# A change to a kernel

A Trainium2 kernel in Tile. Each change is traced through the code before it is run; then its result is given, and at the end why.

## The inputs

From the reference program:

~~~python
D_MODEL = 1024
BATCH = 1
SEQ = 512
DEPTH = 2
EXPAND = 2
D_MIX = EXPAND * D_MODEL
D_CONV = D_MIX // 2
D_RET = D_MIX - D_CONV
CONV_GROUPS = 8
CONV_K = 3
RET_HEADS = 8
RET_HEAD_DIM = D_RET // RET_HEADS
CHUNK = 128
ROPE_BASE = 10000.0
NORM_EPS = 1e-6
IN_COLS = 4 * D_CONV + 4 * D_RET
N_META = 16
EPS = 1e-6
SSD_D_INNER = 2 * D_MODEL
SSD_HEAD_DIM = 64
SSD_HEADS = SSD_D_INNER // SSD_HEAD_DIM
SSD_GROUPS = 8
SSD_HPG = SSD_HEADS // SSD_GROUPS
SSD_STATE = 128
SSD_CONV = 4
SSD_CHUNK = 128
SSD_CONV_DIM = SSD_D_INNER + 2 * SSD_GROUPS * SSD_STATE
SSD_IN_DIM = SSD_D_INNER + SSD_CONV_DIM + SSD_HEADS
MLA_HEADS = 16
MLA_NOPE = 64
MLA_ROPE = 32
MLA_V = 64
MLA_QK = MLA_NOPE + MLA_ROPE
MLA_Q_RANK = 384
MLA_KV_RANK = 256
MLA_IN_DIM = MLA_Q_RANK + MLA_KV_RANK + MLA_ROPE
ROPE_THETA = 10000.0
ATTN_BLOCK = 128
D_FF = 4 * D_MODEL
N_SSD_LAYERS = (DEPTH + 1) // 2
N_MLA_LAYERS = DEPTH // 2
_drawn_inputs = setup_inputs
def setup_inputs(seed=0):
    out = dict(first_inputs(seed))
    for name, value in second_inputs(seed + 1).items():
        if name != "x":
            out[name + "_2"] = value
    return out
def setup_inputs(seed=0):
    import zlib
    import numpy as np
    out = dict(_drawn_inputs(seed))
    spreads = {}
    factors = {'ln_mix_2': 3.541,
     'ln_mlp_2': 3.41,
     'ssd_conv_b_2': 3.505,
     'ssd_norm_2': 5.149,
     'mla_q_a_norm_2': 8.0,
     'mla_kv_a_norm_2': 8.0,
     'mla_q_norm_2': 8.0,
     'mla_k_norm_2': 8.0,
     'ssd_d_2': 4.262}
    for name, (base, spread) in spreads.items():
        noise = np.random.default_rng([zlib.crc32(name.encode()), seed]).standard_normal(out[name].shape)
        drawn = base * np.exp(spread * noise) if base else spread * noise
        out[name] = __import__('jax').numpy.asarray(drawn.astype(out[name].dtype))
    for name, factor in factors.items():
        out[name] = (out[name] * factor).astype(out[name].dtype)
    return out
~~~

## The kernel

This version passes the check below. Parts that the changes do not touch are left out, as marked.

~~~python
import math
from contextlib import ExitStack
import numpy as np
import concourse.bass as bass
import concourse.tile as tile
from concourse import mybir
F32 = mybir.dt.float32
F32R = mybir.dt.float32r
I32 = mybir.dt.int32
BF16 = mybir.dt.bfloat16
AF = mybir.ActivationFunctionType
ALU = mybir.AluOpType
PSUM = bass.MemoryType.PSUM
P = 128
D = 1024
SEQ = 512
META = 16
T2 = SEQ + META
HW = T2 // 2
EPS = 1e-6
RET_HEADS = 8
CAST = 2
NRING = 9
MAGIC = 12582912.0
TWO_PI = 2.0 * math.pi
class Stream:
    def __init__(self, tc, pool):
        self.nc = tc.nc
        self.pool = pool
        self.plan = []
        self.done = []
        self.pos = 0
    def add(self, key, loads, kt, cols, perm=None, rcols=None):
        self.plan.append((key, loads, kt, cols, perm, rcols or cols))
    def _emit(self, i):
        nc = self.nc
        key, loads, kt, cols, perm, rcols = self.plan[i]
        hi = self.pool.tile([P, 2048], F32R, tag="whi", name=f"whi{i}", bufs=2)
        lo = self.pool.tile([P, 2048], F32R, tag="wlo", name=f"wlo{i}", bufs=2)
        raw = self.pool.tile([P, 2048], F32, tag="wraw", name=f"wraw{i}", bufs=2)
# ... lines 41 to 59 left out
        self.done.append((hv, lv))
    def next(self, key):
        i = self.pos
        assert self.plan[i][0] == key, (self.plan[i][0], key)
        while len(self.done) <= min(i + 1, len(self.plan) - 1):
            self._emit(len(self.done))
        self.pos += 1
        r = self.done[i]
        self.done[i] = None
        return r
def build(ctx, tc, a, stop=None):
    nc = tc.nc
    V = nc.vector
    out = a["out"]
    cp = ctx.enter_context(tc.tile_pool(name="cp", bufs=1))
    wp = ctx.enter_context(tc.tile_pool(name="wp", bufs=2))
    xp = ctx.enter_context(tc.tile_pool(name="xp", bufs=1))
    ring = ctx.enter_context(tc.tile_pool(name="ring", bufs=1))
    psum = ctx.enter_context(tc.tile_pool(name="psum", bufs=1, space=PSUM))
    ws = Stream(tc, wp)
# ... lines 80 to 106 left out
    def plan_mlp(i):
        up, dn = a["mlp_w_up_2"][i], a["mlp_w_down_2"][i]
        for f in range(4):
            for q in range(4):
                c0 = 1024 * f + 256 * q
                ws.add(("up", i, f, q), [(0, up[:, c0 : c0 + 256])], 8, 256)
            for q in range(4):
                ws.add(("dn", i, f, q), [(0, dn[1024 * f : 1024 * f + 1024, 256 * q : 256 * q + 256])], 8, 256)
    plan_mlp(0)
    mw_in, mw_q, mw_kv, mw_out = (a[n][0] for n in ("mla_w_in_2", "mla_w_q_b_2", "mla_w_kv_b_2", "mla_w_out_2"))
    for q in range(2):
        ws.add(("mi", q), [(0, mw_in[:, 256 * q : 256 * q + 256])], 8, 256)
    def perm_i(d, r):
        hv = [(d[:, :, 0:128], r[:, :, 0:128])]
        for i in range(2):
            hv += [(d[:, :, 128 + 32 * i : 144 + 32 * i], r[:, :, 144:160]),
                   (d[:, :, 144 + 32 * i : 160 + 32 * i], r[:, :, 128:144]),
                   (d[:, :, 192 + 32 * i : 224 + 32 * i], r[:, :, 128:160])]
        return hv
    def perm_q(d, r):
        d = d.rearrange("p k (h c) -> p k h c", h=4)
        r = r.rearrange("p k (h c) -> p k h c", h=4)
        return [(d[:, :, :, 0:96], r), (d[:, :, :, 96:112], r[:, :, :, 80:96]),
                (d[:, :, :, 112:128], r[:, :, :, 64:80])]
    def perm_kv(d, r):
        r = r.rearrange("p k (h c) -> p k h c", h=4)
        return [(d[:, :, 256 * i : 256 * i + 256].rearrange("p k (h c) -> p k h c", h=4),
                 r[:, :, :, 64 * i : 64 * i + 64]) for i in range(2)]
    ws.add(("mi", 2), [(0, mw_in[:, 512:672])], 8, 256, perm_i, 160)
    for b in range(4):
        ws.add(("qb", b), [(0, mw_q[:, 384 * b : 384 * b + 384])], 3, 512, perm_q, 384)
        ws.add(("kvb", b), [(0, mw_kv[:, 512 * b : 512 * b + 512])], 2, 512, perm_kv, 512)
    for q in range(4):
        ws.add(("mo", q), [(0, mw_out[:, 256 * q : 256 * q + 256])], 8, 256)
    plan_mlp(1)
    PB = [psum.tile([P, 2, 512], F32, name=f"pb{i}") for i in range(4)]
    BANK = [PB[i // 2][:, i % 2] for i in range(8)]
    turn = [0, 0]
    def acc():
        turn[0] += 1
        return BANK[(turn[0] - 1) % 4]
    def acc2():
        turn[1] += 1
        return PB[(turn[1] - 1) % 2]
    ident = cp.tile([P, P], F32, name="ident")
    nc.scalar.dma_start(ident, a["c_ident"])
    ones = cp.tile([P, P], F32, name="ones")
    V.memset(ones, 1.0)
    eps = cp.tile([P, 1], F32, name="eps")
    V.memset(eps, EPS)
    tri = cp.tile([P, P], F32, name="tri")
    cols = cp.tile([P, 4], F32, name="cols")
    Rx = cp.tile([P, T2], F32, name="Rx")
    vec = cp.tile([P, 3 * P], F32, name="vec")
    xres = cp.tile([P, 8, T2], F32, name="xres")
    V_PRE, V_POST, V_CW, V_LNM, V_LNF = 0, 16, 32, 80, 96
    V_SCW, V_SCB, V_SNG, V_QA, V_KVA = 128, 256, 288, 304, 307
    class Operand:
        def __init__(self, name):
            self.t = [[xp.tile([P, 4, T2], F32R, tag=f"x{q}{i}", name=f"x{q}{i}_{name}") for i in range(2)]
                      for q in "hl"]
        def __call__(self, q, k, cs):
            return self.t[q][k // 4][:, k % 4, cs]
    def gcol(base, i):
        return vec[:, base + i : base + i + 1]
    def prep(X, k, cs, g, src=None):
        src = xres[:, k, cs] if src is None else src
        nc.scalar.activation(X(0, k, cs), src, AF.Identity, scale=g)
        V.scalar_tensor_tensor(X(1, k, cs), src, g, X(0, k, cs).bitcast(F32), ALU.mult, ALU.subtract)
    def mm3(outs, w, wsl, x, nk):
        for k in range(nk):
            for wq, xq in ((0, 0), (0, 1), (1, 0)):
                for ps, cs in outs:
                    nc.tensor.matmul(ps, w[wq][:, k, wsl], x(xq, k, cs), start=(k == 0 and wq + xq == 0),
                                     stop=(k == nk - 1 and wq == 1))
    def mm3t(ps, w, csl, x, ts_, nk):
        for k in range(nk):
            for xq, wq in ((0, 0), (0, 1), (1, 0)):
                nc.tensor.matmul(ps, x(xq, k, ts_), w[wq][:, k, csl], start=(k == 0 and wq + xq == 0),
                                 stop=(k == nk - 1 and xq == 1))
    def mixop(mix):
        return lambda q, k, cs: mix[k][q][:, cs]
    def rsqrt_small(y, m, t):
        V.tensor_scalar(y.bitcast(I32), m.bitcast(I32), -0.5, 1597463007.0, ALU.mult, ALU.add)
        for _ in range(3):
            V.tensor_tensor(t, y, y, ALU.mult)
            V.scalar_tensor_tensor(t, t, -0.5, m, ALU.mult, ALU.mult)
            V.scalar_tensor_tensor(y, t, 1.5, y, ALU.add, ALU.mult)
    def mix_tile(name):
        h = ring.tile([P, T2], F32R, tag="mixh", name=f"mh_{name}", bufs=NRING)
        l = ring.tile([P, T2], F32R, tag="mixl", name=f"ml_{name}", bufs=NRING)
        return h, l
    def split(dst, src, cs):
        h, l = dst
        nc.scalar.copy(h[:, cs], src)
        V.tensor_tensor(l[:, cs], src, h[:, cs].bitcast(F32), ALU.subtract)
    def sq_acc(mk, dst, k, src, name):
        if k == 0:
            nc.scalar.activation(dst, src, AF.Square)
        else:
            v = mk(name)[:, : src.shape[-1]]
            nc.scalar.activation(v, src, AF.Square)
            nc.gpsimd.tensor_tensor(dst, dst, v, ALU.add)
    def rstd(dst, sums, n, bank):
        ps = bank[:, : sums.shape[-1]]
        nc.tensor.matmul(ps, ones, sums, start=True, stop=True)
        nc.scalar.activation(dst, ps, AF.Sqrt, bias=eps, scale=1.0 / n)
        V.reciprocal(dst, dst)
    def halves(t):
        return t.rearrange("p (h c) -> p h c", h=2)
    CS = QS = slice(META, T2)
    HS = (slice(0, HW), slice(HW, T2))
    PARTS = ((0, 256), (256, 512))
    FULL = ((0, 512),)
    MS = slice(0, SEQ)
    HI, LO = slice(64, P), slice(0, 64)
    with ExitStack() as c1:
        bp = c1.enter_context(tc.tile_pool(name="bp", bufs=1))
        def tmp(name, bufs=8):
            return bp.tile([P, 512], F32, tag="tmp", name=name, bufs=bufs)
        def sqt(name):
            return bp.tile([P, 512], F32, tag="sqt", name=name, bufs=2)
        C0, C1, D0, D1 = BANK[4:]
        R = bp.tile([P, SEQ], F32, name="R")
        RR = CR = bp.tile([P, SEQ], F32, name="CR")
        SR = bp.tile([P, SEQ], F32, name="SR")
        Rt = bp.tile([P, 4], F32, name="Rt")
        sums = bp.tile([P, SEQ], F32, name="sums1")
        oS = bp.tile([P, 8, SEQ], F32, name="oS")
# ... lines 236 to 239 left out
        vrow = bp.tile([P, 512], F32, tag="pt0", name="vrow", bufs=1)
# ... lines 241 to 256 left out
        X = Operand("l0")
# ... lines 258 to 264 left out
        def late_vectors():
# ... lines 266 to 268 left out
            mt = bp.tile([P, 4, 256], F32, tag="v", name="mt", bufs=2).rearrange("p a b -> p (a b)")
# ... lines 270 to 280 left out
        def rotary_tables():
            pos = bp.tile([P, SEQ], I32, tag="tmp", name="pos", bufs=8)
# ... lines 283 to 332 left out
            nc.sync.dma_start(rot[1], sn)
        def dense(key, x, parts=None, off=META):
            w = ws.next(key)
            res = []
            for o0, o1 in (parts or FULL):
                for n in range(2):
                    ps = acc()[:, : o1 - o0]
                    mm3([(ps, slice(off + o0, off + o1))], w, slice(P * n, P * n + P), x, 8)
                    res.append((n, o0, o1, ps))
            return res
        for l in range(2):
# ... lines 344 to 392 left out
            for p in range(4):
                qk = []
                for nm in ("q", "k"):
                    for n, _, _, ps in dense((l, nm, p), X):
                        t1 = bp.tile([P, 512], F32, tag=f"rt{nm}", name=f"{nm}r{l}{p}{n}", bufs=2)
# ... lines 398 to 404 left out
                v = bp.tile([P, 4, 256], F32, tag="v", name=f"v{l}{p}", bufs=2)
# ... lines 406 to 415 left out
                ss = bp.tile([P, 24], F32, tag="ss", name=f"ss{l}{p}", bufs=2)
                for n in range(2):
# ... lines 418 to 422 left out
                    for j in range(4):
# ... lines 424 to 426 left out
                        t = bp.tile([P, wd], F32, tag=f"pt{j}", name=f"pt{l}{h}{j}", bufs=1)
# ... lines 428 to 482 left out
            X = Xn
            if stop == f"b1_{l}":
                dump(nc, a, xres, ident, BANK, bp)
                return
    def dense2(w, n, x, nk, late=False):
        ps = acc2()
        outs = [(ps[:, i, :HW], HS[i]) for i in range(2)]
        for o in ([outs] if not late else [[outs[0]], [outs[1]]]):
            mm3(o, w, slice(P * n, P * n + P), x, nk)
        return ps[:, :, :HW]
    def rstd2(dst, sm, n, banks):
        for i in range(2):
            rstd(dst[:, HS[i]], sm[:, HS[i]], n, banks[i])
    with ExitStack() as c2:
        sp = c2.enter_context(tc.tile_pool(name="sp", bufs=1))
        def tmp(name, tag="u", bufs=3):
            return sp.tile([P, T2], F32, tag=tag, name=name, bufs=bufs)
        CH = [(0, META)] + [(META + P * c, P) for c in range(4)]
        small = {n: sp.tile([P, 5, 32], F32, name=n) for n in ("dt", "acs", "wd", "cdec")}
# ... lines 502 to 504 left out
        dcol = sp.tile([P, 16], F32, name="dcol")
# ... lines 506 to 509 left out
        dtb = sp.tile([32, 1], F32, name="dtb")
        nc.gpsimd.dma_start(dtb, a["ssd_dt_bias_2"].rearrange("o h -> h o"))
        ea = sp.tile([P, 32], F32, name="ea")
        nc.gpsimd.dma_start(ea, a["ssd_a_log_2"].partition_broadcast(P))
        nc.scalar.activation(ea, ea, AF.Exp)
        def conv_silu(ps, j, tag, name):
            u = tmp(f"u{name}")
            nc.scalar.copy(halves(u), ps)
            t = sp.tile([P, T2], F32, tag=tag, name=name, bufs=2)
            wc = [gcol(V_SCW, 32 * q + j) for q in range(4)]
            nc.scalar.activation(halves(t), ps, AF.Identity, scale=wc[3], bias=gcol(V_SCB, j))
            for q in (2, 1, 0):
                d = 3 - q
                V.scalar_tensor_tensor(t[:, d:], u[:, : T2 - d], wc[q], t[:, d:], ALU.mult, ALU.add)
            nc.scalar.activation(u, t, AF.Tanh)
            V.scalar_tensor_tensor(t, u, 1.0, t, ALU.add, ALU.mult)
            return t
# ... lines 527 to 590 left out
        for g in range(8):
# ... lines 592 to 613 left out
            for c, (t0, W) in enumerate(CH):
# ... lines 615 to 619 left out
                ab = sp.tile([P, 4, P], F32, tag="ab", name=f"ab{nm}", bufs=2)
# ... lines 621 to 627 left out
                cb = sp.tile([P, P], F32, tag="cb", name=f"cb{nm}", bufs=2)
                V.tensor_tensor(cb[:W, :W], ctr[:W, :W], tri[:W, :W], ALU.mult)
                M = sp.tile([P, 4, P], F32, tag="M", name=f"M{nm}", bufs=2)
# ... lines 631 to 635 left out
                xd = sp.tile([P, 4, 64], F32, tag="xd", name=f"xd{nm}", bufs=2)
                xt = ctr[:W, P : 3 * P].rearrange("p (h e) -> p h e", h=4)
                V.tensor_tensor(xd[:W], xt, dt[:W, c, hs].unsqueeze(2).to_broadcast([W, 4, 64]), ALU.mult)
                if c > 0:
                    eb = sp.tile([P, 4, P], F32, tag="eb", name=f"eb{nm}", bufs=2)
                    nc.gpsimd.dma_start(eb, eacD[hs, ts_].partition_broadcast(P))
                    V.tensor_tensor(eb, eb, Cs[:, ts_].unsqueeze(1).to_broadcast([P, 4, P]), ALU.mult)
                for n in range(2):
                    for i in range(2):
                        h = 2 * n + i
                        o = y[n][64 * i : 64 * i + 64, t0 - y0 : t0 - y0 + W]
                        nc.tensor.matmul(o, xd[:W, h], M[:W, h, :W], start=True, stop=(c == 0))
                        if c > 0:
                            nc.tensor.matmul(o, prev[:, h], eb[:, h], start=False, stop=True)
                if c < 4:
                    xw = sp.tile([P, 4, 64], F32, tag="xw", name=f"xw{nm}", bufs=2)
                    V.tensor_tensor(xw[:W], xt, wd[:W, c, hs].unsqueeze(2).to_broadcast([W, 4, 64]), ALU.mult)
                    Bt = sp.tile([P, P], F32, tag="Bt", name=f"Bt{nm}", bufs=2)
                    nc.scalar.copy(Bt[:W], ctr[:W, 3 * P :])
                    st = D1
                    nc.tensor.matmul(st[:, :256], Bt[:W], xw[:W].rearrange("p h e -> p (h e)"), start=True, stop=True)
                    stv = st[:, :256].rearrange("p (h e) -> p h e", h=4)
                    nx = sp.tile([P, 4, 64], F32, tag="prev", name=f"pv{nm}", bufs=2)
                    if c == 0:
                        nc.scalar.copy(nx, stv)
                    else:
                        V.tensor_tensor(nx, prev, cdec[:, c, hs].unsqueeze(2).to_broadcast([P, 4, 64]), ALU.mult)
                        V.tensor_tensor(nx, stv, nx, ALU.add)
                    prev = nx
                if c in (2, 4):
                    ys = slice(y0, t0 + W)
                    for n in range(2):
                        V.scalar_tensor_tensor(gz[n][:, ys], xs[n][:, ys], dcol[:, 2 * g + n : 2 * g + n + 1],
                                               y[n][:, : t0 + W - y0], ALU.mult, ALU.add)
                        V.tensor_tensor(gz[n][:, ys], gz[n][:, ys], sz[n][:, ys], ALU.mult)
            sqs = []
            rb = tmp(f"rb{g}", "rb", 1)
            if g < 7:
# ... lines 674 to 683 left out
                rs, rm, rt_ = (sp.tile([48, 11], F32, tag=f"rs{i}", name=f"rs{g}{i}", bufs=2) for i in range(3))
# ... lines 685 to 691 left out
                nc.gpsimd.dma_start(rb, d2.rearrange("a b -> (a b)").partition_broadcast(P))
            else:
                bs = [C0, C1]
                for n in range(2):
# ... lines 696 to 701 left out
                    V.reciprocal(rb[:, HS[i]], rb[:, HS[i]])
            for n in range(2):
                V.scalar_tensor_tensor(gz[n], gz[n], gcol(V_SNG, 2 * g + n), rb, ALU.mult, ALU.mult)
                m = mix_tile(f"s{g}{n}")
                split(m, gz[n], slice(0, T2))
                mix.append(m)
        Xn, sums = out_pass(1, mix)
        X = Xn
        rstd2(Rx, sums, D, (C0, C1))
        if stop == "ssd":
            dump(nc, a, xres, ident, BANK, sp)
            return
    with ExitStack() as c3:
        mp = c3.enter_context(tc.tile_pool(name="mp", bufs=1))
        R2 = mp.tile([P, T2], F32, name="R2")
        V.tensor_tensor(R2, Rx, Rx, ALU.mult)
        sums = mp.tile([P, T2], F32, name="sums2")
        def tmp(name):
            return mp.tile([P, T2], F32, tag="r", name=name, bufs=3)
        for f in range(4):
            mix = []
            for q in range(4):
                w = ws.next(("up", 0, f, q))
                for n in range(2):
                    nm = f"{f}{q}{n}"
                    ps = dense2(w, n, X, 8)
                    r = tmp(f"r{nm}")
                    nc.scalar.activation(halves(r), ps, AF.Relu)
                    t = mp.tile([P, T2], F32, tag="t", name=f"t{nm}", bufs=3)
                    V.tensor_tensor(t, r, R2, ALU.mult)
                    V.tensor_tensor(t, t, r, ALU.mult)
                    m = mix_tile(f"u{nm}")
                    split(m, t, slice(0, T2))
                    mix.append(m)
            if f == 3:
                Xn = Operand("a")
            for q in range(4):
                w = ws.next(("dn", 0, f, q))
                for n in range(2):
                    k = 2 * q + n
                    ps = dense2(w, n, mixop(mix), 8)
                    xk = halves(xres[:, k])
                    V.tensor_tensor(xk, ps, xk, ALU.add)
                    if f == 3:
                        prep(Xn, k, slice(0, T2), gcol(V_LNM, 8 + k))
                        sq_acc(tmp, sums, k, xres[:, k], f"msq{k}")
        X = Xn
        rstd2(Rx, sums, D, BANK[4:6])
        if stop == "mlp1":
            dump(nc, a, xres, ident, BANK, mp)
            return
    with ExitStack() as c4:
        ap = c4.enter_context(tc.tile_pool(name="ap", bufs=1))
        def tmp(name, tag="tmp", bufs=4):
            return ap.tile([P, T2], F32, tag=tag, name=name, bufs=bufs)
        cyc = {"acc": [0, BANK[0:2]], "pt": [0, BANK[2:4]], "S": [0, BANK[4:7]]}
        def bank(kind):
            c = cyc[kind]
            c[0] += 1
            return c[1][(c[0] - 1) % len(c[1])]
        mneg = ap.tile([P, P], BF16, name="mneg")
        idb = ap.tile([P, P], BF16, name="idb")
        V.tensor_copy(idb, ident)
        mf = tmp("mf")
        V.tensor_scalar(mf[:, :P], tri, 1.0e30, -1.0e30, ALU.mult, ALU.add)
        mtp = bank("pt")
        nc.tensor.transpose(mtp[:, :P], mf[:, :P], ident)
        V.tensor_copy(mneg, mtp[:, :P])
        sel = ap.tile([P, 24], F32, name="sel")
        nc.sync.dma_start(sel, a["c_sel"])
        gsel = tmp("gsel")
        nc.sync.dma_start(gsel[:96, : 4 * P], a["c_gsel"])
        gr = ap.tile([96, 2], F32, name="gr")
        nc.sync.dma_start(gr[:, 0:1], a["mla_q_norm_2"].rearrange("o h -> h o"))
        nc.sync.dma_start(gr[:, 1:2], a["mla_k_norm_2"].rearrange("o h -> h o"))
        V.tensor_scalar(gr[:, 0:1], gr[:, 0:1], 96.0 ** -0.5, None, ALU.mult)
        gps = bank("pt")
        for i in range(4):
            nc.tensor.matmul(gps[:, 2 * i : 2 * i + 2], gsel[:96, P * i : P * i + P], gr, start=True, stop=True)
        gc = ap.tile([P, 8], F32, name="gc")
        V.tensor_copy(gc, gps[:, :8])
        tq = ap.tile([P, SEQ], F32, name="tq")
        tkc, tks = tmp("tkc"), tmp("tks")
        nc.sync.dma_start(tq[HI], a["c_rope"][0, :, META:])
        nc.sync.dma_start(tkc[HI], a["c_rope"][1])
        nc.sync.dma_start(tks[HI], a["c_rope"][2])
        V.tensor_scalar(tq[HI], tq[HI], gc[HI, 2:3], None, ALU.mult)
        V.tensor_scalar(tkc[HI], tkc[HI], gc[HI, 5:6], None, ALU.mult)
        V.tensor_scalar(tks[HI], tks[HI], gc[HI, 7:8], None, ALU.mult)
        V.tensor_tensor(tkc[HI], tkc[HI], Rx[HI], ALU.mult)
        V.tensor_tensor(tks[HI], tks[HI], Rx[HI], ALU.mult)
        lat = [ap.tile([P, T2], F32, tag="lat", name=f"lat{t}", bufs=3) for t in range(5)]
        def latent(t0, n, gb):
            sm = tmp(f"lsm{t0}", "lsm", 1)
            for i in range(n):
                t = t0 + i
                ps = mdense(t)
                V.tensor_tensor(halves(lat[t]), ps, halves(Rx), ALU.mult)
                sq_acc(tmp, sm, i, lat[t], f"lsq{t}")
            Rl = tmp(f"lR{t0}", "lR", 1)
            rstd2(Rl, sm, 128 * n, BANK[4:6])
            res = []
            for i in range(n):
                l_ = lat[t0 + i]
                V.tensor_tensor(l_, l_, Rl, ALU.mult)
                h_, lo_ = mix_tile(f"lat{t0}{i}")
                nc.scalar.activation(h_, l_, AF.Identity, scale=gcol(gb, i))
                V.scalar_tensor_tensor(lo_, l_, gcol(gb, i), h_.bitcast(F32), ALU.mult, ALU.subtract)
                res.append((h_, lo_))
            return res
        mw = [None]
        def mdense(t):
            if t % 2 == 0:
                mw[0] = ws.next(("mi", t // 2))
            return dense2(mw[0], t % 2, X, 8)
        qlat = latent(0, 3, V_QA)
        kvlat = latent(3, 2, V_KVA)
        ps = mdense(5)
        kps = ap.tile([P, T2], F32, name="kps")
        V.memset(kps, 0.0)
        kr = ap.tile([P, T2], F32, name="kr")
        krt = tmp("krt")
        V.tensor_tensor(halves(kps)[:32], ps[:32], halves(Rx)[:32], ALU.mult)
        V.tensor_tensor(halves(kr)[HI], ps[HI], halves(tkc)[HI], ALU.mult)
        V.tensor_tensor(halves(krt)[HI], ps[LO], halves(tks)[HI], ALU.mult)
        nc.scalar.activation(kps[:32], kps[:32], AF.Square)
        V.tensor_tensor(kr[HI], kr[HI], krt[HI], ALU.add)
        def project(b):
            w = ws.next(("qb", b))
            Qh = xp.tile([P, 4, T2], F32, tag=f"xh{b % 2}", name=f"Q{b}")
            Kh = xp.tile([P, 4, T2], F32, tag=f"xl{b % 2}", name=f"K{b}")
            sqs = []
            for h in range(4):
                ps = bank("acc")
                mm3([(ps, QS)], w, slice(P * h, P * h + P), mixop(qlat), 3)
                nc.scalar.activation(Qh[LO, h, :SEQ], ps[LO], AF.Identity, scale=gc[LO, 0:1])
                V.tensor_tensor(Qh[HI, h, :SEQ], ps[HI], tq[HI], ALU.mult)
                s = tmp(f"qs{b}{h}")
                nc.scalar.activation(s[:, :SEQ], ps, AF.Square)
                sqs.append(s)
            rp = bank("acc")
            for h in range(4):
                nc.tensor.matmul(rp[:4], sel[:, 4 * h : 4 * h + 4], sqs[h][:, :SEQ], start=(h == 0), stop=(h == 3))
            row = ap.tile([4, T2], F32, tag="row", name=f"qrow{b}", bufs=2)
            nc.scalar.copy(row[:, :SEQ], rp[:4])
            tp = bank("acc")
            for i in range(4):
                nc.tensor.transpose(tp[:, 4 * i : 4 * i + 4], row[:, P * i : P * i + P], ident[:4, :4])
            rq = ap.tile([P, 4, 4], F32, tag="rq", name=f"rq{b}", bufs=2)
            rqf = rq.rearrange("p i h -> p (i h)")
            rt_ = ap.tile([P, 32], F32, tag="rqt", name=f"rqt{b}", bufs=2)
            V.tensor_scalar(rt_[:, :16], tp[:, :16], 1.0 / 96.0, EPS, ALU.mult, ALU.add)
            rsqrt_small(rqf, rt_[:, :16], rt_[:, 16:])
            w = ws.next(("kvb", b))
            sqs = []
            for j in range(2):
                s = tmp(f"ks{b}{j}")
                for i in range(2):
                    ps = bank("acc")
                    mm3([(ps[:, :HW], HS[i])], w, slice(P * j, P * j + P), mixop(kvlat), 2)
                    for e, r in enumerate((LO, HI)):
                        nc.scalar.activation(Kh[LO, 2 * j + e, HS[i]], ps[r, :HW], AF.Identity, scale=gc[r, 1:2])
                    nc.scalar.activation(s[:, HS[i]], ps[:, :HW], AF.Square)
                sqs.append(s)
            row = ap.tile([4, T2], F32, tag="row", name=f"krow{b}", bufs=2)
            for i in range(2):
                rp = bank("acc")
                for j, s in enumerate(sqs + [kps]):
                    nc.tensor.matmul(rp[:4, :HW], sel[:, 16 + 4 * j : 20 + 4 * j] if j < 2 else ones[:, :4],
                                     s[:, HS[i]], start=(j == 0), stop=(j == 2))
                nc.scalar.copy(row[:, HS[i]], rp[:4, :HW])
            d1 = tc.dram_tile([4, T2], F32, name=f"kd{b}")
            d2 = tc.dram_tile([4, T2], F32, name=f"ke{b}")
            rs, rm, rt_ = (ap.tile([64, 33], F32, tag=f"rs{i}", name=f"krs{b}{i}", bufs=1) for i in range(3))
            nc.sync.dma_start(d1, row)
            nc.sync.dma_start(rm, d1.rearrange("h (a b) -> (h a) b", b=33))
            V.tensor_scalar(rm, rm, 1.0 / 96.0, EPS, ALU.mult, ALU.add)
            rsqrt_small(rs, rm, rt_)
            nc.sync.dma_start(d2.rearrange("h (a b) -> (h a) b", b=33), rs)
            for h in range(4):
                rb = tmp(f"kR{b}{h}", "kR", 2)
                nc.sync.dma_start(rb, d2[h].partition_broadcast(P))
                V.tensor_tensor(Kh[LO, h], Kh[LO, h], rb[LO], ALU.mult)
                V.tensor_tensor(Kh[HI, h], kr[HI], rb[HI], ALU.mult)
            v = ap.tile([P, 5, 256], F32, tag="v", name=f"v{b}", bufs=2)
            for c in range(5):
                c0 = 0 if c == 0 else META + P * (c - 1)
                o = bank("acc")[:, :256]
                mm3t(o, w, slice(256, 512), mixop(kvlat), slice(c0, c0 + P), 2)
                nc.scalar.copy(v[:, c], o)
            return Qh, Kh, v, rq
        mix = []
        p0s = []
        for i in range(2):
            t = ap.tile([P, SEQ], F32, name=f"p0{i}")
            V.memset(t, 0.0)
            p0s.append(t)
        def attend(b, Qh, Kh, v, rq):
            for hp in range(2):
                op = BANK[7]
                for e in range(2):
                    h = 2 * hp + e
                    p0 = p0s[e]
                    for i in range(4):
                        nm = f"{b}{h}{i}"
                        L = META + P * (i + 1)
                        n = P * (i + 1)
                        cs_ = [(0, L)] if L <= 512 else [(0, HW), (HW, T2)]
                        st = ap.tile([P, 8], F32, tag="st", name=f"st{nm}", bufs=4)
                        r_ = rq[:, i, h : h + 1]
                        sps = []
                        for j, (c0, c1_) in enumerate(cs_):
                            sp_ = bank("S")[:, : c1_ - c0]
                            nc.tensor.matmul(sp_, Qh[:, h, P * i : P * i + P], Kh[:, h, c0:c1_], start=True, stop=(c1_ < L))
                            if c1_ == L:
                                nc.tensor.matmul(sp_[:, L - c0 - P :], idb, mneg, start=False, stop=True)
                            V.tensor_reduce(st[:, j : j + 1], sp_, mybir.AxisListType.X, ALU.max, negate=True)
                            sps.append(sp_)
                        if len(cs_) == 2:
                            V.tensor_tensor(st[:, 0:1], st[:, 0:1], st[:, 1:2], ALU.min)
                        V.tensor_tensor(st[:, 0:1], st[:, 0:1], r_, ALU.mult)
                        p = ap.tile([P, T2], F32, tag="p", name=f"p{nm}", bufs=3)
                        for j, (c0, c1_) in enumerate(cs_):
                            nc.scalar.activation(p[:, c0:c1_], sps[j], AF.Exp, bias=st[:, 0:1], scale=r_,
                                                 accum_out=st[:, 4 + j : 5 + j])
                        if len(cs_) == 2:
                            V.tensor_tensor(st[:, 4:5], st[:, 4:5], st[:, 5:6], ALU.add)
                        V.reciprocal(st[:, 2:3], st[:, 4:5])
                        V.tensor_scalar(p[:, :L], p[:, :L], st[:, 2:3], None, ALU.mult)
                        pt = ap.tile([P, SEQ], F32, tag="pT", name=f"pT{nm}", bufs=2)
                        pst = bank("pt")
                        if i < 3:
                            nc.tensor.transpose(pst[:META, n : n + P], p[:, :META], ident)
                        for c in range(i + 1):
                            nc.tensor.transpose(pst[:, P * c : P * c + P], p[:, META + P * c : META + P * c + P], ident)
                        if i % 2 == 0:
                            nc.scalar.copy(pt[:, :n], pst[:, :n])
                        else:
                            V.tensor_copy(pt[:, :n], pst[:, :n])
                        ps0 = pst[:META, n : n + P] if i < 3 else None
                        if i == 3:
                            ps0 = bank("pt")[:META, :P]
                            nc.tensor.transpose(ps0, p[:, :META], ident)
                        nc.scalar.copy(p0[:META, P * i : P * i + P], ps0)
                        o = op[64 * e : 64 * e + 64, P * i : P * i + P]
                        nc.tensor.matmul(o, v[:, 0, 64 * h : 64 * h + 64], p0[:, P * i : P * i + P], start=True, stop=False)
                        for c in range(i + 1):
                            nc.tensor.matmul(o, v[:, c + 1, 64 * h : 64 * h + 64], pt[:, P * c : P * c + P],
                                             start=False, stop=(c == i))
                m = mix_tile(f"a{b}{hp}")
                split(m, op, slice(0, SEQ))
                mix.append(m)
        cur = project(0)
        for b in range(4):
            nxt = project(b + 1) if b < 3 else None
            attend(b, *cur)
            cur = nxt
        Xn = Operand("m1")
        sums = tmp("asums")[:, :SEQ]
        for q in range(4):
            w = ws.next(("mo", q))
            for n in range(2):
                ps = acc()
                mm3([(ps, slice(0, SEQ))], w, slice(P * n, P * n + P), mixop(mix), 8)
                k = 2 * q + n
                xk = xres[:, k, QS]
                V.tensor_tensor(xk, ps, xk, ALU.add)
                prep(Xn, k, QS, gcol(V_LNF, 8 + k))
                sq_acc(tmp, sums, k, xk, f"asq{k}")
        X = Xn
        rstd(Rx[:, QS], sums, D, BANK[4])
        if stop == "mla":
            dump(nc, a, xres, ident, BANK, ap)
            return
    with ExitStack() as c5:
        mp = c5.enter_context(tc.tile_pool(name="mq", bufs=1))
        R2 = mp.tile([P, SEQ], F32, name="R2b")
        V.tensor_tensor(R2, Rx[:, QS], Rx[:, QS], ALU.mult)
        rt = mp.tile([P, 4, D], F32, name="rt")
        for f in range(4):
            mix = []
            for q in range(4):
                w = ws.next(("up", 1, f, q))
                for n in range(2):
                    nm = f"{f}{q}{n}"
                    ps = acc()
                    mm3([(ps, QS)], w, slice(P * n, P * n + P), X, 8)
                    r = mp.tile([P, SEQ], F32, tag="r", name=f"r{nm}", bufs=3)
                    nc.scalar.activation(r, ps, AF.Relu)
                    t = mp.tile([P, SEQ], F32, tag="t", name=f"t{nm}", bufs=3)
# ... lines 992 to 996 left out
            if f == 0:
                for b in range(4):
                    for hh in range(2):
                        tp = BANK[4 + hh]
                        for k in range(4):
                            nc.tensor.transpose(tp[:, P * k : P * k + P],
                                                xres[:, 4 * hh + k, META + P * b : META + P * b + P], ident)
                        V.tensor_copy(rt[:, b, 512 * hh : 512 * hh + 512], tp)
            for q in range(4):
                w = ws.next(("dn", 1, f, q))
                ds_ = slice(256 * q, 256 * q + 256)
                for b in range(4):
                    ps = acc()[:, :256]
                    mm3t(ps, w, slice(0, 256), mixop(mix), slice(P * b, P * b + P), 8)
                    V.tensor_tensor(rt[:, b, ds_], ps, rt[:, b, ds_], ALU.add)
                    if f == 3:
                        nc.sync.dma_start(out[0, P * b : P * b + P, ds_], rt[:, b, ds_])
def dump(nc, a, xres, ident, banks, pool):
    for b in range(4):
        for hh in range(2):
            ps = banks[4 + hh]
            for k in range(4):
                nc.tensor.transpose(ps[:, P * k : P * k + P], xres[:, 4 * hh + k, META + P * b : META + P * b + P], ident)
            t = pool.tile([P, 512], F32, tag="dmp", name=f"dmt{b}{hh}", bufs=1)
            nc.vector.tensor_copy(t, ps)
            nc.sync.dma_start(a["out"][0, P * b : P * b + P, 512 * hh : 512 * hh + 512], t)
INV_FREQ = [
    1065353216, 1063104471, 1061157137, 1059470816, 1058010522, 1056527311, 1054337179, 1052440603,
# ... lines 1025 to 1031 left out
def constants():
# ... lines 1033 to 1035 left out
    cols[:, 0] = np.concatenate([inv, inv])
    cols[:64, 1] = -1.0
    cols[64:, 1] = 1.0
    cols[:META, 2] = 1.0
    sel = np.zeros((P, 24), f)
    for h in range(4):
        sel[:96, 5 * h] = 1.0
    sel[:64, 16] = sel[64:, 17] = sel[:64, 22] = sel[64:, 23] = 1.0
    gsel = np.zeros((96, 4 * P), f)
    for p in range(P):
        i, r1, r2 = p % 16, 64 + p % 16, 80 + p % 16
        gsel[p % 64, p] = 1.0
        if p >= 64:
            blk = (p - 64) // 16
            gsel[(r1, r2, r2, r1)[blk], P + p] = (1.0, 1.0, -1.0, 1.0)[blk]
            gsel[(r1, r2)[blk % 2], 2 * P + p] = 1.0
            gsel[(r2, r1)[blk % 2], 3 * P + p] = (-1.0, 1.0)[blk % 2]
    rinv = f(1.0) / (f(10000.0) ** (np.arange(0, 32, 2, dtype=f) / f(32.0)))
    ang = (np.arange(T2, dtype=f)[None, :] * rinv[np.arange(64) % 16, None]).astype(np.float64)
    co, si = np.cos(ang), np.sin(ang)
    rope = np.stack([np.concatenate([co[:32], si[32:]]), co, si]).astype(f)
    lg = np.log1p(-np.exp2(-5.0 - np.arange(RET_HEADS, dtype=np.float64)))
    d = np.arange(512)[None, :] - np.arange(P)[:, None]
    dec = np.where(d >= 0, np.exp(lg[:, None, None] * np.maximum(d, 0)[None]), 0.0) * P ** -0.5
    return {"c_ident": np.eye(P, dtype=f), "c_cols": cols, "c_sel": sel, "c_gsel": gsel, "c_rope": rope,
            "c_tri": np.triu(np.ones((P, P), f)), "c_decay": dec.astype(f)}
_INS = ["x", "positions", "pre_norm", "w_in", "conv_w", "w_out", "post_norm", "meta_tokens_2", "ln_mix_2",
        "ln_mlp_2", "ssd_w_in_2", "ssd_conv_w_2", "ssd_conv_b_2", "ssd_dt_bias_2", "ssd_a_log_2", "ssd_d_2",
        "ssd_norm_2", "ssd_w_out_2", "mla_w_in_2", "mla_q_a_norm_2", "mla_w_q_b_2", "mla_kv_a_norm_2",
        "mla_w_kv_b_2", "mla_q_norm_2", "mla_k_norm_2", "mla_w_out_2", "mlp_w_up_2", "mlp_w_down_2"]
def kernel(**inputs):
    import concourse.bacc as bacc
    from concourse.bass_utils import run_bass_kernel_spmd
    nc = bacc.Bacc("TRN2", target_bir_lowering=False, num_devices=1)
    arrays, a = {}, {}
    host = {n: np.ascontiguousarray(inputs[n]) for n in _INS}
    host.update(constants())
    for n, v in host.items():
        arrays[n] = v
        a[n] = nc.dram_tensor(n, v.shape, mybir.dt.from_np(v.dtype), kind="ExternalInput").ap()
    a["out"] = nc.dram_tensor("out_0_dram", (1, SEQ, D), F32, kind="ExternalOutput").ap()
    with tile.TileContext(nc) as tc:
        with ExitStack() as ctx:
            build(ctx, tc, a)
    r = run_bass_kernel_spmd(nc, [arrays], core_ids=[0])
    return r.results[0]["out_0_dram"]
~~~

## The check

Each version is built for the chip and then run in the instruction-level simulator with its race detector on. The run must end, and the outputs must be finite and agree with the reference within bounds. A version can fail by a data race, a semaphore race, a deadlock, NaN or inf, wrong values, a read of memory that it has not written, or a refusal by the build. The simulator fills memory that was never written with NaN and refuses most reads of bytes that still belong to an earlier tile. Tile gives a tile its slot at its first write; tiles of one tag take their slots in the order in which the code first writes them, while other ready work may be reordered; a deadlock over slots is found when the kernel is built.

## Change 1, to the kernel above

~~~diff
--- before.py
+++ after.py
@@ -139,8 +139,11 @@
     for q in range(4):
         ws.add(("mo", q), [(0, mw_out[:, 256 * q : 256 * q + 256])], 8, 256)
     plan_mlp(1)
-    PB = [psum.tile([P, 2, 512], F32, name=f"pb{i}") for i in range(4)]
-    BANK = [PB[i // 2][:, i % 2] for i in range(8)]
+    side = [psum.tile([P, 512], F32, name=f"side{i}") for i in range(4)]
+    pair_ctx = ctx.enter_context(ExitStack())
+    pairs = pair_ctx.enter_context(tc.tile_pool(name="pairs", bufs=1, space=PSUM))
+    PB = [pairs.tile([P, 2, 512], F32, name=f"pb{i}") for i in range(2)]
+    BANK = [PB[i // 2][:, i % 2] for i in range(4)] + side
     turn = [0, 0]
     def acc():
         turn[0] += 1
@@ -711,6 +714,37 @@
         if stop == "ssd":
             dump(nc, a, xres, ident, BANK, sp)
             return
+    c4 = ctx.enter_context(ExitStack())
+    ap0 = c4.enter_context(tc.tile_pool(name="ap0", bufs=1))
+    mneg = ap0.tile([P, P], BF16, name="mneg")
+    idb = ap0.tile([P, P], BF16, name="idb")
+    V.tensor_copy(idb, ident)
+    mf = ap0.tile([P, P], F32, name="mf")
+    V.tensor_scalar(mf, tri, 1.0e30, -1.0e30, ALU.mult, ALU.add)
+    mtp = side[0]
+    nc.tensor.transpose(mtp[:, :P], mf, ident)
+    V.tensor_copy(mneg, mtp[:, :P])
+    sel = ap0.tile([P, 24], F32, name="sel")
+    nc.sync.dma_start(sel, a["c_sel"])
+    gsel = ap0.tile([96, 4 * P], F32, name="gsel")
+    nc.sync.dma_start(gsel, a["c_gsel"])
+    gr = ap0.tile([96, 2], F32, name="gr")
+    nc.sync.dma_start(gr[:, 0:1], a["mla_q_norm_2"].rearrange("o h -> h o"))
+    nc.sync.dma_start(gr[:, 1:2], a["mla_k_norm_2"].rearrange("o h -> h o"))
+    V.tensor_scalar(gr[:, 0:1], gr[:, 0:1], 96.0 ** -0.5, None, ALU.mult)
+    gps = side[1]
+    for i in range(4):
+        nc.tensor.matmul(gps[:, 2 * i : 2 * i + 2], gsel[:, P * i : P * i + P], gr, start=True, stop=True)
+    gc = ap0.tile([P, 8], F32, name="gc")
+    V.tensor_copy(gc, gps[:, :8])
+    tq = ap0.tile([P, SEQ], F32, name="tq")
+    tkc, tks = (ap0.tile([P, T2], F32, name=n) for n in ("tkc", "tks"))
+    nc.sync.dma_start(tq[HI], a["c_rope"][0, :, META:])
+    nc.sync.dma_start(tkc[HI], a["c_rope"][1])
+    nc.sync.dma_start(tks[HI], a["c_rope"][2])
+    V.tensor_scalar(tq[HI], tq[HI], gc[HI, 2:3], None, ALU.mult)
+    V.tensor_scalar(tkc[HI], tkc[HI], gc[HI, 5:6], None, ALU.mult)
+    V.tensor_scalar(tks[HI], tks[HI], gc[HI, 7:8], None, ALU.mult)
     with ExitStack() as c3:
         mp = c3.enter_context(tc.tile_pool(name="mp", bufs=1))
         R2 = mp.tile([P, T2], F32, name="R2")
@@ -750,56 +784,26 @@
         if stop == "mlp1":
             dump(nc, a, xres, ident, BANK, mp)
             return
-    with ExitStack() as c4:
+    with c4:
         ap = c4.enter_context(tc.tile_pool(name="ap", bufs=1))
         def tmp(name, tag="tmp", bufs=4):
             return ap.tile([P, T2], F32, tag=tag, name=name, bufs=bufs)
-        cyc = {"acc": [0, BANK[0:2]], "pt": [0, BANK[2:4]], "S": [0, BANK[4:7]]}
-        def bank(kind):
-            c = cyc[kind]
-            c[0] += 1
-            return c[1][(c[0] - 1) % len(c[1])]
-        mneg = ap.tile([P, P], BF16, name="mneg")
-        idb = ap.tile([P, P], BF16, name="idb")
-        V.tensor_copy(idb, ident)
-        mf = tmp("mf")
-        V.tensor_scalar(mf[:, :P], tri, 1.0e30, -1.0e30, ALU.mult, ALU.add)
-        mtp = bank("pt")
-        nc.tensor.transpose(mtp[:, :P], mf[:, :P], ident)
-        V.tensor_copy(mneg, mtp[:, :P])
-        sel = ap.tile([P, 24], F32, name="sel")
-        nc.sync.dma_start(sel, a["c_sel"])
-        gsel = tmp("gsel")
-        nc.sync.dma_start(gsel[:96, : 4 * P], a["c_gsel"])
-        gr = ap.tile([96, 2], F32, name="gr")
-        nc.sync.dma_start(gr[:, 0:1], a["mla_q_norm_2"].rearrange("o h -> h o"))
-        nc.sync.dma_start(gr[:, 1:2], a["mla_k_norm_2"].rearrange("o h -> h o"))
-        V.tensor_scalar(gr[:, 0:1], gr[:, 0:1], 96.0 ** -0.5, None, ALU.mult)
-        gps = bank("pt")
-        for i in range(4):
-            nc.tensor.matmul(gps[:, 2 * i : 2 * i + 2], gsel[:96, P * i : P * i + P], gr, start=True, stop=True)
-        gc = ap.tile([P, 8], F32, name="gc")
-        V.tensor_copy(gc, gps[:, :8])
-        tq = ap.tile([P, SEQ], F32, name="tq")
-        tkc, tks = tmp("tkc"), tmp("tks")
-        nc.sync.dma_start(tq[HI], a["c_rope"][0, :, META:])
-        nc.sync.dma_start(tkc[HI], a["c_rope"][1])
-        nc.sync.dma_start(tks[HI], a["c_rope"][2])
-        V.tensor_scalar(tq[HI], tq[HI], gc[HI, 2:3], None, ALU.mult)
-        V.tensor_scalar(tkc[HI], tkc[HI], gc[HI, 5:6], None, ALU.mult)
-        V.tensor_scalar(tks[HI], tks[HI], gc[HI, 7:8], None, ALU.mult)
         V.tensor_tensor(tkc[HI], tkc[HI], Rx[HI], ALU.mult)
         V.tensor_tensor(tks[HI], tks[HI], Rx[HI], ALU.mult)
-        lat = [ap.tile([P, T2], F32, tag="lat", name=f"lat{t}", bufs=3) for t in range(5)]
-        def latent(t0, n, gb):
-            sm = tmp(f"lsm{t0}", "lsm", 1)
-            for i in range(n):
-                t = t0 + i
-                ps = mdense(t)
-                V.tensor_tensor(halves(lat[t]), ps, halves(Rx), ALU.mult)
-                sq_acc(tmp, sm, i, lat[t], f"lsq{t}")
+        lat = [ap.tile([P, T2], F32, tag="lat", name=f"lat{t}", bufs=5) for t in range(5)]
+        mw = [None]
+        def mdense(t):
+            if t % 2 == 0:
+                mw[0] = ws.next(("mi", t // 2))
+            return dense2(mw[0], t % 2, X, 8)
+        lsm = [tmp(f"lsm{i}", "lsm", 2) for i in range(2)]
+        def latent(t, sm, first):
+            ps = mdense(t)
+            V.tensor_tensor(halves(lat[t]), ps, halves(Rx), ALU.mult)
+            sq_acc(tmp, sm, 0 if first else 1, lat[t], f"lsq{t}")
+        def latent_norm(t0, n, sm, gb, banks):
             Rl = tmp(f"lR{t0}", "lR", 1)
-            rstd2(Rl, sm, 128 * n, BANK[4:6])
+            rstd2(Rl, sm, 128 * n, banks)
             res = []
             for i in range(n):
                 l_ = lat[t0 + i]
@@ -809,13 +813,11 @@
                 V.scalar_tensor_tensor(lo_, l_, gcol(gb, i), h_.bitcast(F32), ALU.mult, ALU.subtract)
                 res.append((h_, lo_))
             return res
-        mw = [None]
-        def mdense(t):
-            if t % 2 == 0:
-                mw[0] = ws.next(("mi", t // 2))
-            return dense2(mw[0], t % 2, X, 8)
-        qlat = latent(0, 3, V_QA)
-        kvlat = latent(3, 2, V_KVA)
+        for t in range(3):
+            latent(t, lsm[0], t == 0)
+        latent(3, lsm[1], True)
+        qlat = latent_norm(0, 3, lsm[0], V_QA, side[:2])
+        latent(4, lsm[1], False)
         ps = mdense(5)
         kps = ap.tile([P, T2], F32, name="kps")
         V.memset(kps, 0.0)
@@ -826,6 +828,15 @@
         V.tensor_tensor(halves(krt)[HI], ps[LO], halves(tks)[HI], ALU.mult)
         nc.scalar.activation(kps[:32], kps[:32], AF.Square)
         V.tensor_tensor(kr[HI], kr[HI], krt[HI], ALU.add)
+        kvlat = latent_norm(3, 2, lsm[1], V_KVA, side[2:])
+        pair_ctx.close()
+        mains = ctx.enter_context(tc.tile_pool(name="mains", bufs=1, space=PSUM))
+        BANK[:4] = [mains.tile([P, 512], F32, name=f"main{i}") for i in range(4)]
+        cyc = {"acc": [0, BANK[0:2]], "pt": [0, BANK[2:4]], "S": [0, BANK[4:7]]}
+        def bank(kind):
+            c = cyc[kind]
+            c[0] += 1
+            return c[1][(c[0] - 1) % len(c[1])]
         def project(b):
             w = ws.next(("qb", b))
             Qh = xp.tile([P, 4, T2], F32, tag=f"xh{b % 2}", name=f"Q{b}")
@@ -971,7 +982,7 @@
         X = Xn
         rstd(Rx[:, QS], sums, D, BANK[4])
         if stop == "mla":
-            dump(nc, a, xres, ident, BANK, ap)
+            dump(nc, a, xres, ident, BANK, xp)
             return
     with ExitStack() as c5:
         mp = c5.enter_context(tc.tile_pool(name="mq", bufs=1))
~~~

### Trace

1. The diff, hunk by hunk.
 - PSUM: four two-bank tiles PB become four one-bank tiles `side0..3` in `psum`, plus two two-bank `pb0..1` in a new pool `pairs`, held by `pair_ctx`. BANK[0:4] are the pair halves, BANK[4:8] are side.
 - After c2: `c4` is entered early, with pool `ap0` holding mneg, idb, mf, sel, gsel, gr, gc, tq, tkc, tks. The mask and gain setup moves ahead of the MLP and uses side[0] and side[1].
 - `with ExitStack() as c4` becomes `with c4`; the old setup is removed; `lat` goes to bufs=5; `lsm` becomes two tiles, bufs=2; `latent` is split into `latent` and `latent_norm`.
 - The order becomes latent 0,1,2,3, norm of q, latent 4, mdense(5), norm of kv.
 - `pair_ctx.close()`, then pool `mains` with four one-bank tiles replacing BANK[:4]; `cyc` is built afterwards.
 - The mla dump takes its tile from `xp`.

2. PSUM space. Side is 4 × 2 KiB and the pairs 2 × 4 KiB, 16 KiB in all, which is the whole PSUM. After the close, mains takes 4 × 2 KiB in place of the 8 KiB of pairs. Do psum and pairs nest? psum was opened first on `ctx`, pairs later through `pair_ctx`, so closing pairs frees the top PSUM pool. The SBUF pools opened in between are in another memory.

3. Is every user of PB still served? `acc2` returns `PB[(turn[1] - 1) % 2]`, indices 0 and 1 only, and both exist. `acc` reads `BANK[... % 4]`; BANK is a list and `BANK[:4] = [...]` alters it in place, so the closure sees mains afterwards. `C0, C1, D0, D1 = BANK[4:]` now names side tiles, each [P,512]. `BANK[4:]` is a list of four. `rstd` takes `bank[:, : sums.shape[-1]]`, which works on a tile as on a view. Some left-out lines may use PB[2] or PB[3] (80 to 106, 344 to 482, 527 to 590); these are not printed and are not guessed at.

4. After the close, who touches pb? `dense2` is last called by mdense(5), whose `ps` is read by the kps, kr and krt lines, all before `pair_ctx.close()`. Later code uses `bank(...)`, `acc()`, BANK[4] and BANK[7]. In c5, `acc()` gives mains and `BANK[4 + hh]` gives side. No dense2 follows. Is the release ordered? Tile generates a release depending on all accessors, so the mains' first writes wait for the last pb readers.

5. Lifetime of mains: entered on `ctx` after `pair_ctx` and c4, so it is closed first at the end of build. c4 was entered on ctx, then entered again by `with c4`. ExitStack's `__enter__` only returns itself; leaving `with c4` closes ap and ap0, and ctx's later exit of c4 runs an empty stack. The same holds for pair_ctx after its explicit close. On a stop return, `with c4` not yet entered, ctx closes it. Harmless.

6. SBUF pool nesting. ap0 opens after c2 has closed; c3's mp opens above it and closes; ap opens above ap0. Leaving c4 closes ap, then ap0: LIFO. mains is PSUM and lies outside that stack. Good.

7. SBUF space in c3. ap0 adds per partition: mneg 256, idb 256, mf 512, sel 96, gsel 2048, gr 8, gc 32, tq 2048, tkc and tks 2112 each, about 9.5 KB with padding. c3's mp needs R2, sums, r×3, t×3: 8 × 2112 = 16,896. Sum about 26.4 KB, well under what c4 carries.

8. SBUF space in c4. Removed from ap: mneg, idb, sel, gr, gc, tq; these move, and ap0 also holds mf 512, gsel 2048, tkc, tks 4224. Formerly mf, gsel, tkc, tks took tmp-tag slots, four of which remain. lat grows by 2 × 2112 and lsm by 2112. Growth is 512 + 2048 + 4224 + 6336 = 13,120 bytes.
 Can the total be formed? cp: ident 512, ones 512, eps, tri 512, cols, Rx 2112, vec 1536, xres 16,896: about 22.1 KB. wp: six slots of 8192 = 49,152. xp: four tags of 4×528×4 = 8448 = 33,792. ring: 18 × 2112 = 38,016. Outer sum about 143,100.
 ap0 about 9,500. ap: tmp 4×2112 = 8448; lat 10,560; lsm 4224; lR 2112; kps, kr 4224; row 2×2112 = 4224; rq 128; rqt 256; rs three × 132; kR 4224; v 2×5120 = 10,240; p0 two × 2048 = 4096; st 128; p 3×2112 = 6336; pT 2×2048 = 4096. Sum about 63,700.
 Total about 216,300 bytes. The usable limit per the Trainium skill's SBUF page is about 208 KiB = 212,992. This needs bytes.

9. Bytes. cp: 512+512+4+512+16+2112+1536+16,896 = 22,100; with small tiles padded to 32 bytes, 22,144. Outer: 22,144 + 49,152 + 33,792 + 38,016 = 143,104.
 ap0: 256+256+512+96+2048+32+32+2048+4224 = 9504.
 ap: 8448+10,560 = 19,008; +4224 = 23,232; +2112 = 25,344; kps, kr 4224 = 29,568; row 4224 = 33,792; rq 2×64 = 33,920; rqt 2×128 = 34,176; rs 3×132, padded 160, = 34,656; kR 4224 = 38,880; v 10,240 = 49,120; p0 4096 = 53,216; st 4×32 = 53,344; p 6336 = 59,680; pT 4096 = 63,776.
 Total 143,104 + 9504 + 63,776 = 216,384 bytes, 3392 above 212,992. Before: growth 13,120 less, 203,264, which fits. `krt` is in tag tmp, `asums` too, so nothing is counted twice.

10. Does the sum hold an error? The growth was checked: lat 3 to 5 is 4224, lsm 1 to 2 is 2112, ap0's former tmp-slot tiles 6784: 13,120. The outer pools all remain open: they are entered on ctx. The c2 and c3 pools are closed by then. ring's NRING is 9, both tags [P,528] F32R, 4 bytes. wp's three tags have bufs 2 of 2048 four-byte elements. Left-out cp lines could only add. The page's 208 KiB is approximate, 224 less 16 KiB of descriptor scratch, and is exact by that arithmetic: 229,376 − 16,384 = 212,992. Whether this builder reserves the whole carveout is the remaining uncertainty.

11. Remaining places. Slots of tmp in the latent phase: lsq tiles and krt only, four slots. sq_acc with k=1 accumulates on gpsimd in SBUF, legal. lsm0 is written at t=0, lsm1 at t=3, in order. mw for t=4 is ws.next(("mi",2)), in plan order; t=3 uses mi 1 as loaded at t=2. mix_tile use: 5 held in ring of 9, plus 8 in mix as before. mf written fully, gsel 96 rows fully; gr is [96,2] and contracts 96 rows. tkc multiplies by Rx after c3's rstd2. `side[0]` single-shot transposes carry no open group.

12. Weighing. Dataflow, PSUM reuse and ordering close. The one fault found is the c4 SBUF total, 216,384 bytes against 212,992, met when the pool `ap` is placed at build, on every schedule. The forecast is a refusal for space, with doubt resting on the exact reserve.

Verdict before the run: the build refuses it (chance of passing: 27 in 100).

### Result

The version was refused by the build.

~~~text
ValueError: Not enough space for pool "ap" with 62.28125 kb per partition, max_allocated=0 in MemoryType.SB. There was 58.8125 kb per partition left
  Pool allocated at kernel.py:788
  line 1089, in kernel: with ExitStack() as ctx:
~~~

## Trying a fix

Steps 8 and 9 found this: `ap` takes 62.28125 KiB, their 63,776 bytes, but 58.8125 KiB remain, so 3552 bytes must go. A fourth `lat` slot suffices, since `lat4` follows the q norm (2112 saved); `gsel` is dead before `tkc` is written, so they can share (2048 saved).

~~~diff
--- before.py
+++ after.py
@@ -727,5 +727,5 @@
     sel = ap0.tile([P, 24], F32, name="sel")
     nc.sync.dma_start(sel, a["c_sel"])
-    gsel = ap0.tile([96, 4 * P], F32, name="gsel")
+    gsel = ap0.tile([96, 4 * P], F32, tag="tkc", name="gsel")
     nc.sync.dma_start(gsel, a["c_gsel"])
     gr = ap0.tile([96, 2], F32, name="gr")
@@ -739,5 +739,5 @@
     V.tensor_copy(gc, gps[:, :8])
     tq = ap0.tile([P, SEQ], F32, name="tq")
-    tkc, tks = (ap0.tile([P, T2], F32, name=n) for n in ("tkc", "tks"))
+    tkc, tks = (ap0.tile([P, T2], F32, tag=n, name=n) for n in ("tkc", "tks"))
     nc.sync.dma_start(tq[HI], a["c_rope"][0, :, META:])
     nc.sync.dma_start(tkc[HI], a["c_rope"][1])
@@ -791,5 +791,5 @@
         V.tensor_tensor(tkc[HI], tkc[HI], Rx[HI], ALU.mult)
         V.tensor_tensor(tks[HI], tks[HI], Rx[HI], ALU.mult)
-        lat = [ap.tile([P, T2], F32, tag="lat", name=f"lat{t}", bufs=5) for t in range(5)]
+        lat = [ap.tile([P, T2], F32, tag="lat", name=f"lat{t}", bufs=4) for t in range(5)]
         mw = [None]
         def mdense(t):
~~~

The patch frees 4160 bytes against 3552 missing, leaving 608. `tkc` waits for the four `gps` matmuls, and `lat4` waits for the q norm's reads of `lat0`; neither earlier use depends on the later tile, so no slot cycle arises. The doubt is a second fault behind the space refusal, likeliest in the move from `pairs` to `mains`, whose release order looks sound. Chance of passing: 86 in 100.

The patched version passed the check.

The run confirms that the shortage is gone and that the move from `pairs` to `mains` passes; the patched version was not run on a chip. It cures the fault. The cuts save 2112 and 2048 bytes, so neither alone would do. Given up: the fifth `lat` slot, and `tkc`'s load before `gsel`'s last read. `mf` could likewise share `tks`. "their 63,776 bytes" is step 9's; step 8 has "about 63,700".

## Why change 1 failed

The rule is the message's: a pool needs its whole per-partition size free when it is placed above those still open. Before the change, `mf`, `gsel`, `tkc` and `tks` took rotating `tmp` slots, and `lat` and `lsm` had fewer slots. By the same count the original `ap` needed 60,160 bytes with 69,728 left; that margin of 9568 protected it, and the growth of 13,120 exceeds it.

On a chip. The build refuses this version, so no program exists and nothing reaches a chip.

The trace in hindsight. The forecast was right, by the real cause. Step 9 decided it: its `ap` sum equals the message's size exactly. The overrun there is false: "Total 143,104 + 9504 + 63,776 = 216,384 bytes, 3392 above 212,992", and step 12 sets the same two totals against each other. The message gives an overrun of 3552, so with that limit the other pools hold 152,768 rather than 152,608. On that count step 9's 203,264 for the version before is 160 short too. The missing 160 bytes do not appear in the printed tiles; step 10 allowed that left-out lines "could only add". The result settles step 10's doubt as far as the verdict needs, though the message does not tell whether the 160 bytes are hidden tiles or a larger reserve. The refused version never ran, so it did not test steps 3 and 4 on PSUM reuse. Step 3 left open whether hidden lines use PB[2] or PB[3]; the patched version, which keeps the new banks, built and ran.

To carry over. When setup tiles move from rotating tag slots into a pool that stays open beneath a later one, add both pools in bytes, including every raised `bufs`, against what the enclosing pools leave at the later pool's opening.
